# A change to a kernel

A Trainium2 kernel in Tile. Each change is traced through the code before it is run; then its result is given, and at the end why.

## The inputs

From the reference program:

~~~python
D_MODEL = 1024
BATCH = 1
SEQ = 256
DEPTH = 1
DEC_BATCH = 1
DEC_SEQ = 2048
PAST_LEN = 128
GLA_HEADS = 4
GLA_WIDTH = D_MODEL // 2
GLA_DV = GLA_WIDTH // GLA_HEADS
GLA_DK = GLA_DV // 2
GLA_KWIDTH = GLA_HEADS * GLA_DK
GLA_GATE_RANK = 16
GLA_GATE_TAU = 16.0
GLA_CHUNK = 64
SGU_HEADS = 4
SGU_WIDTH = D_MODEL // 4
SGU_HEAD_DIM = SGU_WIDTH // SGU_HEADS
SGU_CHUNK = 128
POOL_WINDOWS = (2, 4, 8, 16)
POOL_GROUPS = len(POOL_WINDOWS)
POOL_WIDTH = D_MODEL // 4
POOL_GROUP_DIM = POOL_WIDTH // POOL_GROUPS
MIX_WIDTH = GLA_WIDTH + SGU_WIDTH + POOL_WIDTH
D_FF = ((8 * D_MODEL // 3 + 127) // 128) * 128
EPS = 1e-6
IN_PARTS = (GLA_KWIDTH, GLA_KWIDTH, GLA_WIDTH, GLA_WIDTH, 2 * GLA_GATE_RANK,
            SGU_WIDTH, SGU_WIDTH, POOL_WIDTH)
IN_WIDTH = sum(IN_PARTS)
IN_SPLITS = tuple(int(s) for s in np.cumsum(IN_PARTS)[:-1])
kernel_name = "hybrid_gla_sgu_pool_encoder"
_first_inputs = setup_inputs
_narrow_inputs = setup_inputs
~~~

The reference program's inputs, by name, type and shape:

~~~text
x_prompt: float32 [1, 256, 1024]
x_sample: float32 [1, 2048, 1024]
norm1_g: float32 [1, 1024]
w_in: float32 [1, 1024, 2336]
gla_gate_w2: float32 [1, 2, 16, 256]
gla_gate_b: float32 [1, 2, 256]
gla_norm_g: float32 [1, 512]
sgu_ln_g: float32 [1, 256]
sgu_ln_b: float32 [1, 256]
sgu_w: float32 [1, 4, 128, 128]
sgu_b: float32 [1, 4, 128]
pool_w: float32 [1, 4, 64, 64]
pool_scale: float32 [1, 256]
w_o: float32 [1, 1024, 1024]
norm2_g: float32 [1, 1024]
w_ffn_in: float32 [1, 1024, 5632]
conv_w: float32 [1, 3, 2816]
conv_b: float32 [1, 2816]
w_ffn_out: float32 [1, 2816, 1024]
norm_f: float32 [1024]
~~~

## The kernel

This version passes the check below. Parts that the changes do not touch are left out, as marked.

~~~python
import heapq
from contextlib import ExitStack
import numpy as np
import concourse.bass as bass
import concourse.tile as tile
from concourse import mybir
from concourse._compat import with_exitstack
F32 = mybir.dt.float32
F32R = mybir.dt.float32r
U8 = mybir.dt.uint8
AF = mybir.ActivationFunctionType
ALU = mybir.AluOpType
PSUM = bass.MemoryType.PSUM
DRAM = bass.MemoryType.DRAM
P = 128
D = 1024
KD = D // P
S_SAMPLE = 2048
S_PROMPT = 256
T = S_SAMPLE + S_PROMPT
NT = T // P
DFF = 2816
NJ = DFF // P
EPS = 1e-6
W1C = 1312
W2C = 1024
NRAW = 4
NAO = 10
NSR = 4
NTMP = 15
G1 = (0, 512, 896, 1312)
PARTS = (3, 3, 4, 4, 4, 4)
NU = max(PARTS)
CW = 292
C_ID = 0
C_TF = 128
C_TB = 256
C_MF = 384
C_MB = 512
C_CI = 640
C_IW = 642
C_EL = 644
C_ER = 660
C_N = 676
V_G1 = 0
V_SO = 8
V_G2 = 16
V_NF = 24
V_SB = 32
V_CW = 36
V_CB = V_CW + 3 * NJ
V_N = V_CB + NJ
CH = 288
BLOCKS = [
# ... lines 55 to 58 left out
SUPERS = [(12, 4), (8, 4), (16, 2), (4, 4), (0, 4)]
class Pipe:
    def __init__(self):
        self.pos, self.n, self.heap = 0, 0, []
    def add(self, gen, delay=0):
        self.n += 1
        heapq.heappush(self.heap, (self.pos + delay, self.n, gen))
    def step(self):
        at, n, gen = heapq.heappop(self.heap)
        try:
            d = next(gen)
        except StopIteration:
            return
        heapq.heappush(self.heap, (max(at, self.pos) + d, n, gen))
    def tick(self):
        self.pos += 1
        while self.heap and self.heap[0][0] <= self.pos:
            self.step()
    def flush(self):
        while self.heap:
            self.step()
@with_exitstack
def trunk(ctx: ExitStack, tc: tile.TileContext, xT, wa, wb, gw2, gb, rows, wsT, plw, wo, w1, w2, vec, cst, yT):
    nc = tc.nc
    V, SC, GP, TE, SY = nc.vector, nc.scalar, nc.gpsimd, nc.tensor, nc.sync
    const = ctx.enter_context(tc.tile_pool(name="const", bufs=1))
    rawp = ctx.enter_context(tc.tile_pool(name="rawp", bufs=NRAW, side="right"))
    psp = ctx.enter_context(tc.tile_pool(name="psp", bufs=1, space=PSUM))
    dr = ctx.enter_context(tc.tile_pool(name="dr", bufs=1, space=DRAM))
    ctx.enter_context(tc.manual_schedule(engines={mybir.EngineType.PE}))
    def ps(name):
        return psp.tile([P, 512], F32, tag="ps", name=name, bufs=5)
    def pmt(name):
        return psp.tile([P, 512], F32, tag="pm", name=name, bufs=3)
    def rawt(name):
        return rawp.tile([P, 1024], F32, tag="raw", name=name)
    d_q = [dr.tile([P, 512], F32, name=f"dq{i}") for i in range(NT)]
    d_o = [dr.tile([P, 512], F32, name=f"do{i}") for i in range(NT)]
    d_e = [dr.tile([P, 512], F32, name=f"de{i}") for i in range(NT)]
    d_c = [dr.tile([P, 2, 2, P], F32, name=f"dc{i}") for i in range(NT)]
    d_w = [dr.tile([P, KD, P], F32, name=f"dw{c}") for c in range(KD)]
    d_x = {s: dr.tile([P, KD, n * P], F32, name=f"dx{s}") for s, n in SUPERS}
    cs = const.tile([P, C_N], F32, name="cs")
    vc = const.tile([P, V_N], F32, name="vc")
    ident = cs[:, C_ID:C_ID + P]
    tri = const.tile([P, 2, P], F32R, name="tri")
    msk = const.tile([P, 2, P], U8, name="msk")
    ones = const.tile([P, P], F32, name="ones")
    V.memset(ones, 1.0)
    mhalf = const.tile([P, 8], F32, name="mhalf")
    V.memset(mhalf, -0.5)
    rr = const.tile([P, NT], F32, name="rr")
    rh = const.tile([P, NT], F32, name="rh")
    cc = const.tile([P, NT, 4], F32, name="cc")
    r2 = const.tile([P, NT], F32, name="r2")
    def split(hi, lo, src, scale=None, eng=None):
        if scale is None:
            SC.activation(hi, src, AF.Copy)
            (eng or V).tensor_tensor(out=lo, in0=src, in1=hi.bitcast(F32), op=ALU.subtract)
        else:
            SC.activation(hi, src, AF.Copy, scale=scale)
            V.scalar_tensor_tensor(out=lo, in0=src, scalar=scale, in1=hi.bitcast(F32),
                                   op0=ALU.mult, op1=ALU.subtract)
    def mm3(out, lh, ll, rhs_h, rhs_l, first, last):
        TE.matmul(out, lh, rhs_h, start=first, stop=False)
        TE.matmul(out, lh, rhs_l, start=False, stop=False)
        TE.matmul(out, ll, rhs_h, start=False, stop=last)
    h4 = lambda t_: t_.rearrange("p (h d) -> p h d", h=4)
    v4 = lambda t_: t_.rearrange("p (h e d) -> p h e d", h=4, e=2)
    pipe = Pipe()
    SC.preload_act_table_set("natural_log_exp_and_others")
    pre = {}
    def pool(name, bufs, side=None):
        return tc.alloc_tile_pool(name=name, bufs=bufs, side=side, reuse_waits="tile")
    xpool = pool("xpool", 2)
    if True:
# ... lines 135 to 138 left out
        wh = [wp.tile([P, 2, W1C], F32R, name=f"wk{k}") for k in range(KD)]
        XW = 16 + P
        PAD = 8
        xs, post = {}, {}
        def load1(i):
            xt = xpool.tile([P, KD, P], F32, tag="xt", name="xt")
            SY.dma_start(out=xt, in_=xT[i])
            xs[i] = [xt]
        def prep1(i):
            xt = xs[i][0]
            xh = xpool.tile([P, KD, P], F32R, tag="xh", name="xh")
            xl = xpool.tile([P, KD, P], F32R, tag="xl", name="xl")
            split(xh, xl, xt)
            sq = sp.tile([P, KD, P], F32, tag="sq", name="sq", bufs=1)
            SC.activation(sq, xt, AF.Square)
            GP.tensor_tensor(out=sq[:, 0:4], in0=sq[:, 0:4], in1=sq[:, 4:8], op=ALU.add)
            GP.tensor_tensor(out=sq[:, 0:2], in0=sq[:, 0:2], in1=sq[:, 2:4], op=ALU.add)
            GP.tensor_tensor(out=sq[:, 0], in0=sq[:, 0], in1=sq[:, 1], op=ALU.add)
            xs[i] = (xh, xl, sq)
        load1(0)
        SY.dma_start(out=vc, in_=vec)
        HW1 = W1C // 2
        for k in range(KD):
            for a in range(2):
                raw = rawt("rawa")
                SY.dma_start(out=raw[:, 0:HW1], in_=wa[k][:, a * HW1:(a + 1) * HW1])
                split(wh[k][:, 0, a * HW1:(a + 1) * HW1], wh[k][:, 1, a * HW1:(a + 1) * HW1], raw[:, 0:HW1],
                      vc[:, V_G1 + k:V_G1 + k + 1])
            if k == 0:
                prep1(0)
                load1(1)
            if k == 1:
                prep1(1)
        SY.dma_start(out=cs, in_=cst)
        V.tensor_copy(tri[:, 0, :], cs[:, C_TF:C_TF + P])
        V.tensor_copy(tri[:, 1, :], cs[:, C_TB:C_TB + P])
# ... lines 175 to 179 left out
        SY.dma_start(out=zr[96:98, 0:512], in_=gb)
        zw = sp.tile([98, 512], F32R, name="zw", bufs=1)
        SC.activation(zw, zr[:, 0:512], AF.Copy)
        V.tensor_tensor(out=zw[32:64], in0=zr[32:64, 0:512], in1=zw[32:64].bitcast(F32), op=ALU.subtract)
        zl = sp.tile([98, 512], F32R, tag="qd", name="zl", bufs=1)
        V.tensor_tensor(out=zl[96:98], in0=zr[96:98, 0:512], in1=zw[96:98].bitcast(F32), op=ALU.subtract)
        SY.dma_start(out=zw[97:98].bitcast(F32), in_=zl[97:98].bitcast(F32))
        pw = sp.tile([P, 2, P], F32, name="pw", bufs=1)
        SY.dma_start(out=pw, in_=plw)
        NZ = 2
        af = [sp.tile([P, 512], F32, name=f"af{i}", bufs=1) for i in range(NZ)]
        ab = [sp.tile([P, 512], F32, name=f"ab{i}", bufs=1) for i in range(NZ)]
        for t_ in af + ab:
            GP.memset(t_, 0.0)
        lrs = [sp.tile([98, P], F32R, name=f"lrs{i}", bufs=1) for i in range(NZ)]
        for t_ in lrs:
            GP.memset(t_[96:98].bitcast(F32), 1.0)
        def stat1(i):
            pss = ps("pss")
            TE.matmul(pss[:, 0:1], xs[i][2][:, 0], ones[:, 0:1], start=True, stop=True)
            ms = sp.tile([P, 1], F32, tag="ms", name="ms")
            V.tensor_scalar(out=ms, in0=pss[:, 0:1], scalar1=1.0 / D, scalar2=EPS, op0=ALU.mult, op1=ALU.add)
            GP.tensor_tensor(out=rr[:, i:i + 1], in0=ms, in1=mhalf[:, 0:1], op=ALU.pow)
            GP.tensor_scalar(out=rh[:, i:i + 1], in0=rr[:, i:i + 1], scalar1=0.5, scalar2=None, op0=ALU.mult)
        def evac1(i, p1, pm, g):
            c0, c1 = G1[g], G1[g + 1]
            SC.activation(p1[:, c0:c1], pm[g][:, 0:c1 - c0], AF.Copy, scale=rr[:, i:i + 1])
        def main1(tiles):
            p1 = {i: sp.tile([P, W1C], F32, tag="p1", name="p1", bufs=3) for i in tiles}
            pm = {i: [(ps if n else pmt)(f"pm{g}") for g in range(3)] for n, i in enumerate(tiles)}
            def mm(i, k, g):
                xh, xl, _ = xs[i]
                c0, c1 = G1[g], G1[g + 1]
                mm3(pm[i][g][:, 0:c1 - c0], xh[:, k], xl[:, k], wh[k][:, 0, c0:c1], wh[k][:, 1, c0:c1], k == 0, k == KD - 1)
                pipe.tick()
# ... lines 215 to 237 left out
        def post1(i, p1):
# ... lines 239 to 243 left out
            lr3 = sp.tile([P, 3, 32], F32, tag="lr3", name="lr3", bufs=1)
# ... lines 245 to 252 left out
            xp = sp.tile([P, 2, 2 * PAD + P], F32, tag="xp", name="xp", bufs=3)
# ... lines 254 to 257 left out
            e1 = sp.tile([P, 512], F32, tag="e1", name="e1", bufs=1)
# ... lines 259 to 261 left out
            la = sp.tile([P, 512], F32, tag="la", name="la", bufs=1)
            V.scalar_tensor_tensor(out=la, in0=pz, scalar=0.0, in1=e1, op0=ALU.min, op1=ALU.subtract)
            lah = sp.tile([P, 512], F32R, tag="lah", name="lah", bufs=1)
            lal = sp.tile([P, 512], F32R, tag="lal", name="lal", bufs=1)
# ... lines 266 to 287 left out
            qd = sp.tile([P, 512], F32, tag="qd", name="qd", bufs=1)
            kd = sp.tile([P, 512], F32, tag="kd", name="kd", bufs=1)
            SC.activation(qd, pg, AF.Exp)
            SC.activation(kd, pg, AF.Exp, scale=-1.0)
            ee = sp.tile([P, 4, 2], F32, tag="ee", name="ee")
# ... lines 293 to 306 left out
            qT = sp.tile([P, 512], F32, tag="qT", name="qT")
            kT = sp.tile([P, 512], F32, tag="kT", name="kT", bufs=1)
# ... lines 309 to 315 left out
            if not last_of:
                nx = sp.tile([P, 512], F32, tag="sx", name="sx")
# ... lines 318 to 336 left out
            at = sp.tile([P, 512], F32, tag="at", name="at", bufs=1)
# ... lines 338 to 342 left out
            os_ = sp.tile([P, 512], F32, tag="os", name="os", bufs=1)
            SC.activation(os_, po, AF.Copy)
            GP.dma_start(out=d_o[i], in_=os_)
        def pool_tile(i, xp, first, last):
            W = 2 * PAD + P
            s2 = sp.tile([P, 2, W], F32, tag="s2", name="s2", bufs=1)
            s4 = sp.tile([P, 2, W], F32, tag="s4", name="s4", bufs=1)
            s8 = sp.tile([P, W], F32, tag="s8", name="s8", bufs=1)
            s16 = sp.tile([P, W], F32, tag="s16", name="s16", bufs=1)
# ... lines 352 to 355 left out
            dd = sp.tile([P, 2, P], F32, tag="dd", name="dd", bufs=1)
# ... lines 357 to 366 left out
            co = sp.tile([P, 2, 2, P], F32R, tag="co", name="co", bufs=1)
# ... lines 368 to 398 left out
    if True:
# ... lines 400 to 403 left out
        wh = [wp.tile([P, 2, W2C], F32R, name=f"vk{k}") for k in range(KD)]
        ws = wp.tile([P, 4, P], F32, name="ws")
        rw = wp.tile([P, 512], F32, name="rw")
        xs, ld = {}, {}
        ready = pipe.pos + 34
        def hold(d):
            return max(d, ready - pipe.pos)
        def load2(i):
            xt = xpool.tile([P, KD, P], F32, tag="xt", name="xt2")
            SY.dma_start(out=xt, in_=xT[i])
            first_of, last_of = i in (0, 16), i in (15, 17)
            sl = sp2.tile([P, 512], F32, tag="sl", name="sl", bufs=3)
# ... lines 416 to 423 left out
            qT = sp2.tile([P, 512], F32, tag="qT", name="qT2")
            SY.dma_start(out=qT, in_=d_q[i])
            oi = sp2.tile([P, 512], F32, tag="oi", name="oi")
            SY.dma_start(out=oi, in_=d_o[i])
            xh = xpool.tile([P, KD, P], F32R, tag="xh", name="xh2")
            xl = xpool.tile([P, KD, P], F32R, tag="xl", name="xl2")
# ... lines 430 to 438 left out
        def gla2(i, box):
# ... lines 440 to 444 left out
            sq = sp2.tile([P, 512], F32, tag="sq", name="sq2", bufs=1)
            SC.activation(sq, oi, AF.Square)
            so = sp2.tile([P, 4], F32, tag="so", name="so")
# ... lines 448 to 454 left out
        def sgu2(i, pm, get, t0):
            uv = sp2.tile([P, 512], F32, tag="uv", name="uv")
            SC.activation(uv, pm, AF.Gelu_apprx_tanh, scale=rr[:, i:i + 1])
            bs = sp2.tile([P, 8], F32, tag="bs", name="bs")
            V.bn_stats(out=bs[:, 0:6], in_=uv[:, 256:512])
            mv = sp2.tile([P, 2], F32, tag="mv", name="mv")
# ... lines 461 to 463 left out
            vn = sp2.tile([P, 256], F32, tag="vn", name="vn")
# ... lines 465 to 467 left out
            V.tensor_tensor(out=vn, in0=vn, in1=rw[:, 256:512], op=ALU.add)
            yield 8
            pb = ps("pb")
            for h in range(4):
                TE.matmul(pb[:, h * 64:(h + 1) * 64], ws[:, h], vn[:, h * 64:(h + 1) * 64], start=True, stop=True)
            for h in range(4):
                V.scalar_tensor_tensor(out=uv[:, h * 64:(h + 1) * 64], in0=pb[:, h * 64:(h + 1) * 64],
                                       scalar=vc[:, V_SB + h:V_SB + h + 1], in1=uv[:, h * 64:(h + 1) * 64],
                                       op0=ALU.add, op1=ALU.mult)
            yield hold(4)
            mh, ml = get()
            pt = ps("ptu")
            for b in range(2):
                TE.transpose(pt[:, b * P:(b + 1) * P], uv[:, b * P:(b + 1) * P], ident)
            split(mh[:, 4:6, t0:t0 + P], ml[:, 4:6, t0:t0 + P], pt[:, 0:256].rearrange("p (b t) -> p b t", t=P))
        def gate2(i, pm, box, get, t0):
            oi, so = ld[i][2], box["so"]
            th = sp2.tile([P, 512], F32, tag="th", name="th")
            SC.activation(th, pm, AF.Tanh, scale=rh[:, i:i + 1])
            V.scalar_tensor_tensor(out=th, in0=th, scalar=1.0, in1=pm, op0=ALU.add, op1=ALU.mult)
            for h in range(4):
                V.scalar_tensor_tensor(out=th[:, h * P:(h + 1) * P], in0=oi[:, h * P:(h + 1) * P],
                                       scalar=so[:, h:h + 1], in1=th[:, h * P:(h + 1) * P], op0=ALU.mult, op1=ALU.mult)
            yield hold(6)
            mh, ml = get()
            pt = ps("ptg")
            for b in range(4):
                TE.transpose(pt[:, b * P:(b + 1) * P], th[:, b * P:(b + 1) * P], ident)
            split(mh[:, 0:4, t0:t0 + P], ml[:, 0:4, t0:t0 + P], pt.rearrange("p (b t) -> p b t", t=P))
        def pool2(i, get, t0):
            mh, ml = get()
            SY.dma_start(out=mh[:, 6:8, t0:t0 + P].bitcast(F32), in_=d_c[i][:, 0])
            SY.dma_start(out=ml[:, 6:8, t0:t0 + P].bitcast(F32), in_=d_c[i][:, 1])
            return
            yield
        def main2(i, n, get, t0):
            pipe.add(pool2(i, get, t0), hold(6))
            xh, xl = xs[i]
            box = {}
            pipe.add(gla2(i, box), 2)
            pm = [pmt(f"qm{g}") for g in range(2)]
            def mm(k, g):
                mm3(pm[g], xh[:, k], xl[:, k], wh[k][:, 0, g * 512:(g + 1) * 512], wh[k][:, 1, g * 512:(g + 1) * 512],
                    k == 0, k == KD - 1)
                pipe.tick()
            if n == 0:
                for k in range(KD):
                    for g in (1, 0):
                        mm(k, g)
                pipe.add(sgu2(i, pm[1], get, t0))
            else:
                for k in range(KD):
                    mm(k, 1)
                pipe.add(sgu2(i, pm[1], get, t0))
                for k in range(KD):
                    mm(k, 0)
            pipe.add(gate2(i, pm[0], box, get, t0))
        def wo_load(c):
            raw = rawt("rawp")
            rv = raw.rearrange("p (k n) -> p k n", k=KD)
            SY.dma_start(out=rv, in_=d_w[c])
            oh = box2["o"].tile([P, KD, P], F32R, tag="oh", name="oh")
            ol = box2["o"].tile([P, KD, P], F32R, tag="ol", name="ol")
            split(oh, ol, rv)
            return oh, ol
        def xr_load(s, m, c):
            xr = box2["o"].tile([P, 4, P], F32, tag="xr", name="xr")
            SY.dma_start(out=xr[:, 0:m], in_=xT[s:s + m, :, c].rearrange("i p t -> p i t"))
            return xr
        def stat2(s, m, acc):
            pn = ps("pn2")
            for q in range(m):
                TE.matmul(pn[:, q:q + 1], acc[:, q * P:(q + 1) * P], ones[:, 0:1], start=True, stop=True)
            V.tensor_scalar(out=r2[:, s:s + m], in0=pn[:, 0:m], scalar1=1.0 / D, scalar2=EPS, op0=ALU.mult, op1=ALU.add)
            GP.tensor_tensor(out=r2[:, s:s + m], in0=r2[:, s:s + m], in1=mhalf[:, 0:m], op=ALU.pow)
            return
            yield
        def out2(s, m, get, between=None):
            mh, ml = get()
            n = m * P
            acc = box2["acc"].tile([P, 512], F32, tag="acc", name="acc", bufs=1)
            nxt = wo_load(0), xr_load(s, m, 0)
            for c in range(KD):
                (oh, ol), xr = nxt
                if c + 1 < KD:
                    nxt = wo_load(c + 1), xr_load(s, m, c + 1)
                pw_ = pmt("pw")
                for k in range(KD):
                    mm3(pw_[:, 0:n], oh[:, k], ol[:, k], mh[:, k, 0:n], ml[:, k, 0:n], k == 0, k == KD - 1)
                    if between is not None:
                        pipe.tick()
                xf = xr.rearrange("p a t -> p (a t)")[:, 0:n]
                V.tensor_tensor(out=xf, in0=pw_[:, 0:n], in1=xf, op=ALU.add)
                GP.dma_start(out=d_x[s][:, c], in_=xf)
                if c == 0:
                    SC.activation(acc[:, 0:n], xf, AF.Square)
                else:
                    sq = box2["acc"].tile([P, 512], F32, tag="asq", name="asq", bufs=1)
                    SC.activation(sq[:, 0:n], xf, AF.Square)
                    GP.tensor_tensor(out=acc[:, 0:n], in0=acc[:, 0:n], in1=sq[:, 0:n], op=ALU.add)
            pipe.add(stat2(s, m, acc), 12)
        box2 = {}
        def getter(s):
            def get():
                if "o" not in box2:
                    s1p.release()
                    box2["acc"] = pool("accp", 2, "right")
                    box2["o"] = pool("s2o", 2, "right")
                if s not in box2:
                    box2[s] = tuple(box2["o"].tile([P, KD, 512], F32R, tag=f"m{a}", name=f"m{a}", bufs=1) for a in "hl")
                return box2[s]
            return get
        seq = [(s, m, i) for s, m in SUPERS for i in reversed(range(s, s + m))]
        load2(seq[0][2])
        for k in range(KD):
            if k not in pre:
                pre[k] = rawt("rawb")
                SY.dma_start(out=pre[k], in_=wb[k])
            split(wh[k][:, 0], wh[k][:, 1], pre[k], vc[:, V_G1 + k:V_G1 + k + 1])
        SY.dma_start(out=ws, in_=wsT)
        SY.dma_start(out=rw, in_=rows.partition_broadcast(P))
        due = None
        for n, (s, m, i) in enumerate(seq):
            if i == s + m - 1:
                get = getter(s)
            if n + 1 < len(seq):
                load2(seq[n + 1][2])
            main2(i, n, get, (i - s) * P)
            if due is not None:
                out2(*due)
                due = None
            if i == s:
                due = (s, m, get)
        pipe.flush()
        s2p.release()
        w2p.release()
        xpool.release()
    if True:
# ... lines 606 to 608 left out
        def tmp(name):
            return ft.tile([P, CW], F32, tag="t", name=name, bufs=NTMP)
        def cols_of(segs):
            col, out = 0, []
            for (base, S, s0, n) in segs:
                out.append((col, base, S, s0 - 1, s0 + n + 1))
                col += n + 2
            return col, out
        def load_cols(dst, segs, ks, zero):
            for (col, base, S, lo, hi) in cols_of(segs)[1]:
                if lo < 0:
                    zero(dst[:, :, col:col + 1])
                if hi > S:
                    zero(dst[:, :, col + hi - 1 - lo:col + hi - lo])
                for s, m in SUPERS:
                    a, e = max(lo, s * P - base, 0), min(hi, (s + m) * P - base, S)
                    if a < e:
                        o = base - s * P
                        SY.dma_start(out=dst[:, :, col + a - lo:col + e - lo], in_=d_x[s][:, ks, o + a:o + e])
        def zero(ap):
            GP.memset(ap, 0.0)
        def hprep(blk, box):
            w = max(cols_of(segs)[0] for segs in blk)
            rb = []
            for q, segs in enumerate(blk):
                dg = tmp("dg")
                n, cols = cols_of(segs)
                if n < w:
                    zero(dg[:, n:w])
                for (col, base, S, lo, hi) in cols:
                    if lo < 0:
                        zero(dg[:, col:col + 1])
                    if hi > S:
                        zero(dg[:, col + hi - 1 - lo:col + hi - lo])
                    t = max(lo, 0)
                    while t < min(hi, S):
                        i, r = divmod(base + t, P)
                        e = min(t + P - r, hi, S)
                        GP.tensor_scalar(out=dg[:, col + t - lo:col + e - lo], in0=ident[:, r:r + e - t],
                                        scalar1=r2[:, i:i + 1], scalar2=None, op0=ALU.mult)
                        t = e
                rb.append(dg)
            xs = {}
            def fetch(kk):
                for q, segs in enumerate(blk):
                    n = cols_of(segs)[0]
                    for a in range(2):
                        t = tmp("xs").rearrange("p (k n) -> p k n", k=1)
                        if n < w:
                            zero(t[:, :, n:w])
                        load_cols(t, segs, slice(kk + 4 * a, kk + 4 * a + 1), zero)
                        xs[kk, a, q] = t[:, 0, 0:w]
            fetch(0)
            yield 14
            for q in range(2):
                pr = ps("pr")
                TE.matmul(pr[:, 0:w], ones, rb[q][:, 0:w], start=True, stop=True)
                rb[q] = tmp("rb")
                SC.activation(rb[q][:, 0:w], pr[:, 0:w], AF.Copy)
            yield box["wait"]
            B = {n: fb.tile([P, 2, 4, CW], F32R, tag=n, name=n) for n in ("B11", "T2", "T1", "T3", "B21", "T4", "B22")}
            box["B"], box["w"] = B, w
            def put(n, kk, src, eng=None):
                split(B[n][:, 0, kk, 0:w], B[n][:, 1, kk, 0:w], src, eng=eng)
            for kk in range(4):
                if kk < 3:
                    fetch(kk + 1)
                h = {}
                for q in range(2):
                    for a in range(2):
                        k = kk + 4 * a
                        h[a, q] = xs.pop((kk, a, q))
                        V.scalar_tensor_tensor(out=h[a, q], in0=h[a, q], scalar=vc[:, V_G2 + k:V_G2 + k + 1],
                                               in1=rb[q][:, 0:w], op0=ALU.mult, op1=ALU.mult)
                t1, t2, t3, t4 = (tmp(f"t{n}")[:, 0:w] for n in (1, 2, 3, 4))
                V.tensor_tensor(out=t1, in0=h[0, 1], in1=h[0, 0], op=ALU.subtract)
                put("B11", kk, h[0, 0])
                GP.tensor_tensor(out=t2, in0=h[1, 1], in1=t1, op=ALU.subtract)
                GP.tensor_tensor(out=t3, in0=h[1, 1], in1=h[0, 1], op=ALU.subtract)
                put("T2", kk, t2, GP)
                put("T1", kk, t1)
                GP.tensor_tensor(out=t4, in0=h[1, 0], in1=t2, op=ALU.subtract)
                put("T3", kk, t3, GP)
                put("B21", kk, h[1, 0])
                put("T4", kk, t4, GP)
                put("B22", kk, h[1, 1])
                yield 14
        fw = {}
        rw1 = {}
        def loadw1(j):
            ra, ru = rawt("rawa").rearrange("p (k n) -> p k n", k=KD), rawt("rawu").rearrange("p (k n) -> p k n", k=KD)
            SY.dma_start(out=ra, in_=w1[j][:, 0])
            SY.dma_start(out=ru, in_=w1[j][:, 1])
            rw1[j] = ra, ru
        def prepw1(j):
            ra, ru = rw1.pop(j)
            A = {}
            def op(n, src, eng=None):
                A[n] = fa.tile([P, 2, 4, P], F32R, tag="ao", name=n, bufs=NAO)
                split(A[n][:, 0], A[n][:, 1], src, eng=eng)
            def comb(n, a, b, o):
                t = fa.tile([P, 4, P], F32, tag="sr", name=n, bufs=NSR)
                GP.tensor_tensor(out=t, in0=a, in1=b, op=o)
                return t
            op("A11", ra[:, 0:4])
            s1 = comb("S1", ru[:, 0:4], ru[:, 4:8], ALU.add)
            s2 = comb("S2", s1, ra[:, 0:4], ALU.subtract)
            op("S2", s2, GP)
            op("S1", s1, GP)
            s3 = comb("S3", ra[:, 0:4], ru[:, 0:4], ALU.subtract)
            op("S3", s3, GP)
            op("A12", ra[:, 4:8])
            op("A22", ru[:, 4:8])
            s4 = comb("S4", ra[:, 4:8], s2, ALU.subtract)
            op("S4", s4, GP)
            fw[j] = A
        def ffn1(j, box, us):
            A, B, w = fw.pop(j), box["B"], box["w"]
            no = w - 2
            def prod(bank, a, b, start):
                for kk in range(4):
                    st = start and kk == 0
                    o, ah, al, bh, bl = bank[:, 0:w], A[a][:, 0, kk], A[a][:, 1, kk], B[b][:, 0, kk, 0:w], B[b][:, 1, kk, 0:w]
                    TE.matmul(o, ah, bh, start=st, stop=False, skip_group_check=True)
                    TE.matmul(o, ah, bl, start=False, stop=False, skip_group_check=True)
                    TE.matmul(o, al, bh, start=False, stop=kk == 3, skip_group_check=True)
                    pipe.tick()
            def add(out, a, b):
                V.tensor_tensor(out=out, in0=a, in1=b, op=ALU.add)
            pA, pB, pC = ps("fA")[:, 0:CW], ps("fB")[:, 0:CW], pmt("fC")[:, 0:CW]
            e1, e6, u3 = tmp("e1")[:, 0:w], tmp("e6")[:, 0:w], tmp("u3")[:, 0:w]
            prod(pA, "A11", "B11", True)
            SC.activation(e1, pA[:, 0:w], AF.Copy)
            prod(pB, "S2", "T2", True)
            add(e6, pB[:, 0:w], e1)
            prod(pC, "S1", "T1", True)
            prod(pB, "S3", "T3", False)
            add(u3, pB[:, 0:w], e1)
            add(u3, pC[:, 0:w], u3)
            prod(pA, "A12", "B21", False)
            cw = lambda e: vc[:, V_CW + e * NJ + j:V_CW + e * NJ + j + 1]
            out = []
            def gate(a, up):
                t0 = tmp("t0")[:, 0:no]
                SC.activation(t0, a[:, 1:1 + no], AF.Identity, scale=cw(1), bias=vc[:, V_CB + j:V_CB + j + 1])
                V.scalar_tensor_tensor(out=t0, in0=a[:, 0:no], scalar=cw(0), in1=t0, op0=ALU.mult, op1=ALU.add)
                V.scalar_tensor_tensor(out=t0, in0=a[:, 2:2 + no], scalar=cw(2), in1=t0, op0=ALU.mult, op1=ALU.add)
                SC.activation(t0, t0, AF.Silu)
                V.tensor_tensor(out=t0, in0=t0, in1=up[:, 1:1 + no], op=ALU.mult)
                uh = fu.tile([P, CW - 2], F32R, tag="uh", name="uh", bufs=2 * NU + 2)
                ul = fu.tile([P, CW - 2], F32R, tag="ul", name="ul", bufs=2 * NU + 2)
                split(uh[:, 0:no], ul[:, 0:no], t0)
                out.append((uh, ul))
            prod(pB, "A22", "T4", False)
            add(e1, pB[:, 0:w], e1)
            gate(pA, e1)
            prod(pC, "S4", "B22", False)
            add(e6, pC[:, 0:w], e6)
            gate(e6, u3)
            us[j] = out
        gw = {}
        def prepw2(j0, n, c):
            rv = fu.tile([P, NU, P], F32, tag="rg", name="rg", bufs=2)[:, 0:n]
            SY.dma_start(out=rv, in_=w2[c][:, j0:j0 + n])
            gh = fu.tile([P, NU, P], F32R, tag="gh", name="gh", bufs=2)
            gl = fu.tile([P, NU, P], F32R, tag="gl", name="gl", bufs=2)
            split(gh[:, 0:n], gl[:, 0:n], rv)
            gw[j0, c] = gh, gl
        def ffn2(j0, n, c, sel, xs, us, no):
            gh, gl = gw.pop((j0, c))
            for q in sel:
                x2 = xs[q]
                py = pmt("py")
                for k in range(n):
                    uh, ul = us[j0 + k][q]
                    mm3(py[:, 0:no], gh[:, k], gl[:, k], uh[:, 0:no], ul[:, 0:no], k == 0, k == n - 1)
                    pipe.tick()
                V.tensor_tensor(out=x2[:, c, 1:1 + no], in0=py[:, 0:no], in1=x2[:, c, 1:1 + no], op=ALU.add)
        def load2f(segs, q, w):
            x2 = fu.tile([P, KD, CW], F32, tag=f"x2{q}", name="x2")
            n = cols_of(segs)[0]
            if n < w:
                zero(x2[:, :, n:w])
            load_cols(x2, segs, slice(0, KD), zero)
            return x2
        def finish(blk, q, xs, no, wait, gap=0, nxt=None):
            x2 = xs[q]
            acc = tmp("acc")[:, 0:no]
            SC.activation(acc, x2[:, 0, 1:1 + no], AF.Square)
            for k in range(1, KD):
                if gap:
                    yield gap
                s = tmp("sq")[:, 0:no]
                SC.activation(s, x2[:, k, 1:1 + no], AF.Square)
                V.tensor_tensor(out=acc, in0=acc, in1=s, op=ALU.add)
            yield wait
            starts = list(range(0, no - P + 1, P)) + [no - P]
            pn = ps("pn")
            nb = len(starts)
            for b, c0 in enumerate(starts):
                TE.matmul(pn[:, b:b + 1], acc[:, c0:c0 + P], ones[:, 0:1], start=True, stop=True)
            r = ft.tile([P, 4], F32, tag="rt", name="rt", bufs=2)
            V.tensor_scalar(out=r[:, 0:nb], in0=pn[:, 0:nb], scalar1=1.0 / D, scalar2=EPS, op0=ALU.mult, op1=ALU.add)
            GP.tensor_tensor(out=r[:, 0:nb], in0=r[:, 0:nb], in1=mhalf[:, 0:nb], op=ALU.pow)
            dg = tmp("dg")
            for b, c0 in enumerate(starts):
                n = min(P, no - b * P)
                GP.tensor_scalar(out=dg[:, b * P:b * P + n], in0=ident[:, P - n:P], scalar1=r[:, b:b + 1], scalar2=None, op0=ALU.mult)
            yield 20 if gap else 8
            pr = ps("pr")
            TE.matmul(pr[:, 0:no], ones, dg[:, 0:no], start=True, stop=True)
            if gap:
                rb = tmp("rb")
                SC.activation(rb[:, 0:no], pr[:, 0:no], AF.Copy)
                pr = rb
            for k in range(KD):
                if gap:
                    yield gap
                V.scalar_tensor_tensor(out=x2[:, k, 1:1 + no], in0=x2[:, k, 1:1 + no], scalar=vc[:, V_NF + k:V_NF + k + 1],
                                       in1=pr[:, 0:no], op0=ALU.mult, op1=ALU.mult)
                if k % 4 == 3:
                    for (col, base, S, lo, hi) in cols_of(blk[q])[1]:
                        SY.dma_start(out=yT[:, k - 3:k + 1, base + lo + 1:base + hi - 1], in_=x2[:, k - 3:k + 1, col + 1:col + hi - lo - 1])
            if nxt is not None:
                nxt()
        starts = [sum(PARTS[:q]) for q in range(len(PARTS))]
        box = {"wait": 1}
        pipe.add(hprep(BLOCKS[0], box), 1)
        loadw1(0)
        prepw1(0)
        out2(*due, between=pipe)
        pipe.flush()
        box2["o"].release()
        box2["acc"].release()
        fu = pool("fu", 1)
        loadw1(1)
        xs = {q: load2f(segs, q, box["w"]) for q, segs in enumerate(BLOCKS[0])}
        for bi, blk in enumerate(BLOCKS):
            final = bi == len(BLOCKS) - 1
            us = {}
            todo = list(range(NJ))
            no = box["w"] - 2
            nbox = {"wait": 22}
            for q, n in enumerate(PARTS):
                j0 = starts[q]
                lastq = q == len(PARTS) - 1
                while todo and todo[0] < min(j0 + n + 1, NJ):
                    j = todo.pop(0)
                    if j + 1 < NJ or not final:
                        prepw1((j + 1) % NJ)
                    if j + 2 < NJ or not final:
                        loadw1((j + 2) % NJ)
                    if j == NJ - 1 and not final:
                        pipe.add(hprep(BLOCKS[bi + 1], nbox))
                    if j == min(j0 + n, NJ - 1):
                        prepw2(j0, n, 0)
                        prepw2(j0, n, 1)
                    ffn1(j, box, us)
                jobs = [(c, (0, 1)) for c in range(KD)]
                if lastq and final:
                    jobs = [(c, (0, 1)) for c in range(2)] + [(c, (e,)) for e in (0, 1) for c in range(2, KD)]
                for t_, (c, sel) in enumerate(jobs):
                    ffn2(j0, n, c, sel, xs, us, no)
                    if t_ + 2 < len(jobs):
                        prepw2(j0, n, jobs[t_ + 2][0])
                    if lastq and final and c == KD - 1:
                        pipe.add(finish(blk, sel[0], xs, no, 8))
            if final:
                pipe.flush()
            else:
                nx = {}
                for q in range(2):
                    def nxt(q=q, nx=nx, segs=BLOCKS[bi + 1][q], w=nbox["w"]):
                        nx[q] = load2f(segs, q, w)
                    pipe.add(finish(blk, q, xs, no, 20, 2, nxt), 2 + 16 * q)
                xs, box = nx, nbox
        for p_ in (fu, fa, ft, fb):
            p_.release()
def _consts():
    c = np.zeros((P, C_N), np.float32)
    t = np.arange(P)
    c[:, C_ID:C_ID + P] = np.eye(P)
    s, i = t[:, None], t[None, :]
    c[:, C_TF:C_TF + P] = (1.0 * ((i >= 64) & (s >= 64) & (s <= i)) - 1.0 * ((i < 64) & (s > i) & (s < 64))) / 16.0
    c[:, C_TB:C_TB + P] = (1.0 * ((i < 64) & (s >= i) & (s < 64)) - 1.0 * ((i >= 64) & (s >= 64) & (s < i))) / 16.0
# ... lines 894 to 909 left out
def kernel(**inputs):
# ... lines 911 to 937 left out
    cols = [g["norm1_g"][0].reshape(KD, P).T, so.reshape(KD, P).T, g["norm2_g"][0].reshape(KD, P).T,
            g["norm_f"].reshape(KD, P).T, g["sgu_b"][0].T]
# ... lines 940 to 944 left out
    args = [nc.dram_tensor(f"in_{n}", a.shape, mybir.dt.from_np(a.dtype), kind="ExternalInput").ap() for n, a in arrays.items()]
    y = nc.dram_tensor("out_y", (P, KD, T), F32, kind="ExternalOutput").ap()
# ... lines 947 to 954 left out
~~~

## The check

Each version is built for the chip and then run in the instruction-level simulator with its race detector on. The run must end, and the outputs must be finite and agree with the reference within bounds. A version can fail by a data race, a semaphore race, a deadlock, NaN or inf, wrong values, a read of memory that it has not written, or a refusal by the build. The simulator fills memory that was never written with NaN and refuses most reads of bytes that still belong to an earlier tile. Tile gives a tile its slot at its first write; tiles of one tag take their slots in the order in which the code first writes them, while other ready work may be reordered; a deadlock over slots is found when the kernel is built.

## Change 1, to the kernel above

~~~diff
--- before.py
+++ after.py
@@ -28,6 +28,7 @@
 NAO = 10
 NSR = 4
 NTMP = 15
+AB = dict(acc=2, sq=3)
 G1 = (0, 512, 896, 1312)
 PARTS = (3, 3, 4, 4, 4, 4)
 NU = max(PARTS)
@@ -98,6 +99,7 @@
     d_c = [dr.tile([P, 2, 2, P], F32, name=f"dc{i}") for i in range(NT)]
     d_w = [dr.tile([P, KD, P], F32, name=f"dw{c}") for c in range(KD)]
     d_x = {s: dr.tile([P, KD, n * P], F32, name=f"dx{s}") for s, n in SUPERS}
+    d_h = {s: dr.tile([P, KD, n * P], F32, name=f"dh{s}") for s, n in SUPERS}
     cs = const.tile([P, C_N], F32, name="cs")
     vc = const.tile([P, V_N], F32, name="vc")
     ident = cs[:, C_ID:C_ID + P]
@@ -534,18 +536,48 @@
             xr = box2["o"].tile([P, 4, P], F32, tag="xr", name="xr")
             SY.dma_start(out=xr[:, 0:m], in_=xT[s:s + m, :, c].rearrange("i p t -> p i t"))
             return xr
-        def stat2(s, m, acc):
+        def stat2(s, m, acc, width, alloc):
             pn = ps("pn2")
+            per = width // P
             for q in range(m):
-                TE.matmul(pn[:, q:q + 1], acc[:, q * P:(q + 1) * P], ones[:, 0:1], start=True, stop=True)
+                o = q % per * P
+                TE.matmul(pn[:, q:q + 1], acc[q // per][:, o:o + P], ones[:, 0:1], start=True, stop=True)
             V.tensor_scalar(out=r2[:, s:s + m], in0=pn[:, 0:m], scalar1=1.0 / D, scalar2=EPS, op0=ALU.mult, op1=ALU.add)
             GP.tensor_tensor(out=r2[:, s:s + m], in0=r2[:, s:s + m], in1=mhalf[:, 0:m], op=ALU.pow)
-            return
-            yield
+            rb = []
+            for o in range(0, m * P, width):
+                w = min(width, m * P - o)
+                dg = acc[o // width]
+                for q in range(w // P):
+                    i = s + o // P + q
+                    SC.activation(dg[:, q * P:(q + 1) * P], ident, AF.Copy, scale=r2[:, i:i + 1])
+                rb.append((o, w, dg))
+            yield 8
+            for o, w, dg in rb:
+                pr = ps("pr2")
+                TE.matmul(pr[:, 0:w], ones, dg[:, 0:w], start=True, stop=True)
+                SC.activation(dg[:, 0:w], pr[:, 0:w], AF.Copy)
+            pieces = [(c, o, w, dg) for o, w, dg in rb for c in range(KD)]
+            ahead = []
+            for n in range(len(pieces) + 1):
+                if n < len(pieces):
+                    c, o, w, dg = pieces[n]
+                    h = alloc("sq")
+                    SY.dma_start(out=h[:, 0:w], in_=d_x[s][:, c, o:o + w])
+                    ahead.append(h)
+                if n:
+                    c, o, w, dg = pieces[n - 1]
+                    h = ahead.pop(0)
+                    V.scalar_tensor_tensor(out=h[:, 0:w], in0=h[:, 0:w], scalar=vc[:, V_G2 + c:V_G2 + c + 1],
+                                           in1=dg[:, 0:w], op0=ALU.mult, op1=ALU.mult)
+                    SY.dma_start(out=d_h[s][:, c, o:o + w], in_=h[:, 0:w])
+                yield 6
         def out2(s, m, get, between=None):
             mh, ml = get()
             n = m * P
-            acc = box2["acc"].tile([P, 512], F32, tag="acc", name="acc", bufs=1)
+            width = 256
+            alloc = tmp if between else lambda name: box2["acc"].tile([P, 256], F32, tag=name, name=name, bufs=AB[name])
+            acc = [alloc("acc") for _ in range(0, n, width)]
             nxt = wo_load(0), xr_load(s, m, 0)
             for c in range(KD):
                 (oh, ol), xr = nxt
@@ -559,13 +591,15 @@
                 xf = xr.rearrange("p a t -> p (a t)")[:, 0:n]
                 V.tensor_tensor(out=xf, in0=pw_[:, 0:n], in1=xf, op=ALU.add)
                 GP.dma_start(out=d_x[s][:, c], in_=xf)
-                if c == 0:
-                    SC.activation(acc[:, 0:n], xf, AF.Square)
-                else:
-                    sq = box2["acc"].tile([P, 512], F32, tag="asq", name="asq", bufs=1)
-                    SC.activation(sq[:, 0:n], xf, AF.Square)
-                    GP.tensor_tensor(out=acc[:, 0:n], in0=acc[:, 0:n], in1=sq[:, 0:n], op=ALU.add)
-            pipe.add(stat2(s, m, acc), 12)
+                for a, o in zip(acc, range(0, n, width)):
+                    w = min(width, n - o)
+                    if c == 0:
+                        SC.activation(a[:, 0:w], xf[:, o:o + w], AF.Square)
+                    else:
+                        sq = alloc("sq")
+                        SC.activation(sq[:, 0:w], xf[:, o:o + w], AF.Square)
+                        GP.tensor_tensor(out=a[:, 0:w], in0=a[:, 0:w], in1=sq[:, 0:w], op=ALU.add)
+            pipe.add(stat2(s, m, acc, width, alloc), 12)
         box2 = {}
         def getter(s):
             def get():
@@ -614,7 +648,7 @@
                 out.append((col, base, S, s0 - 1, s0 + n + 1))
                 col += n + 2
             return col, out
-        def load_cols(dst, segs, ks, zero):
+        def load_cols(dst, segs, ks, src):
             for (col, base, S, lo, hi) in cols_of(segs)[1]:
                 if lo < 0:
                     zero(dst[:, :, col:col + 1])
@@ -624,30 +658,11 @@
                     a, e = max(lo, s * P - base, 0), min(hi, (s + m) * P - base, S)
                     if a < e:
                         o = base - s * P
-                        SY.dma_start(out=dst[:, :, col + a - lo:col + e - lo], in_=d_x[s][:, ks, o + a:o + e])
+                        SY.dma_start(out=dst[:, :, col + a - lo:col + e - lo], in_=src[s][:, ks, o + a:o + e])
         def zero(ap):
             GP.memset(ap, 0.0)
         def hprep(blk, box):
             w = max(cols_of(segs)[0] for segs in blk)
-            rb = []
-            for q, segs in enumerate(blk):
-                dg = tmp("dg")
-                n, cols = cols_of(segs)
-                if n < w:
-                    zero(dg[:, n:w])
-                for (col, base, S, lo, hi) in cols:
-                    if lo < 0:
-                        zero(dg[:, col:col + 1])
-                    if hi > S:
-                        zero(dg[:, col + hi - 1 - lo:col + hi - lo])
-                    t = max(lo, 0)
-                    while t < min(hi, S):
-                        i, r = divmod(base + t, P)
-                        e = min(t + P - r, hi, S)
-                        GP.tensor_scalar(out=dg[:, col + t - lo:col + e - lo], in0=ident[:, r:r + e - t],
-                                        scalar1=r2[:, i:i + 1], scalar2=None, op0=ALU.mult)
-                        t = e
-                rb.append(dg)
             xs = {}
             def fetch(kk):
                 for q, segs in enumerate(blk):
@@ -656,15 +671,9 @@
                         t = tmp("xs").rearrange("p (k n) -> p k n", k=1)
                         if n < w:
                             zero(t[:, :, n:w])
-                        load_cols(t, segs, slice(kk + 4 * a, kk + 4 * a + 1), zero)
+                        load_cols(t, segs, slice(kk + 4 * a, kk + 4 * a + 1), d_h)
                         xs[kk, a, q] = t[:, 0, 0:w]
             fetch(0)
-            yield 14
-            for q in range(2):
-                pr = ps("pr")
-                TE.matmul(pr[:, 0:w], ones, rb[q][:, 0:w], start=True, stop=True)
-                rb[q] = tmp("rb")
-                SC.activation(rb[q][:, 0:w], pr[:, 0:w], AF.Copy)
             yield box["wait"]
             B = {n: fb.tile([P, 2, 4, CW], F32R, tag=n, name=n) for n in ("B11", "T2", "T1", "T3", "B21", "T4", "B22")}
             box["B"], box["w"] = B, w
@@ -676,10 +685,7 @@
                 h = {}
                 for q in range(2):
                     for a in range(2):
-                        k = kk + 4 * a
                         h[a, q] = xs.pop((kk, a, q))
-                        V.scalar_tensor_tensor(out=h[a, q], in0=h[a, q], scalar=vc[:, V_G2 + k:V_G2 + k + 1],
-                                               in1=rb[q][:, 0:w], op0=ALU.mult, op1=ALU.mult)
                 t1, t2, t3, t4 = (tmp(f"t{n}")[:, 0:w] for n in (1, 2, 3, 4))
                 V.tensor_tensor(out=t1, in0=h[0, 1], in1=h[0, 0], op=ALU.subtract)
                 put("B11", kk, h[0, 0])
@@ -720,7 +726,7 @@
             op("A12", ra[:, 4:8])
             op("A22", ru[:, 4:8])
             s4 = comb("S4", ra[:, 4:8], s2, ALU.subtract)
-            op("S4", s4, GP)
+            op("S4", s4)
             fw[j] = A
         def ffn1(j, box, us):
             A, B, w = fw.pop(j), box["B"], box["w"]
@@ -789,7 +795,7 @@
             n = cols_of(segs)[0]
             if n < w:
                 zero(x2[:, :, n:w])
-            load_cols(x2, segs, slice(0, KD), zero)
+            load_cols(x2, segs, slice(0, KD), d_x)
             return x2
         def finish(blk, q, xs, no, wait, gap=0, nxt=None):
             x2 = xs[q]
@@ -813,7 +819,7 @@
             dg = tmp("dg")
             for b, c0 in enumerate(starts):
                 n = min(P, no - b * P)
-                GP.tensor_scalar(out=dg[:, b * P:b * P + n], in0=ident[:, P - n:P], scalar1=r[:, b:b + 1], scalar2=None, op0=ALU.mult)
+                SC.activation(dg[:, b * P:b * P + n], ident[:, P - n:P], AF.Copy, scale=r[:, b:b + 1])
             yield 20 if gap else 8
             pr = ps("pr")
             TE.matmul(pr[:, 0:no], ones, dg[:, 0:no], start=True, stop=True)
@@ -832,12 +838,11 @@
             if nxt is not None:
                 nxt()
         starts = [sum(PARTS[:q]) for q in range(len(PARTS))]
-        box = {"wait": 1}
+        box = {"wait": 14}
         pipe.add(hprep(BLOCKS[0], box), 1)
         loadw1(0)
         prepw1(0)
         out2(*due, between=pipe)
-        pipe.flush()
         box2["o"].release()
         box2["acc"].release()
         fu = pool("fu", 1)
@@ -848,7 +853,7 @@
             us = {}
             todo = list(range(NJ))
             no = box["w"] - 2
-            nbox = {"wait": 22}
+            nbox = {"wait": 30}
             for q, n in enumerate(PARTS):
                 j0 = starts[q]
                 lastq = q == len(PARTS) - 1
~~~

### Trace

1. The diff, hunk by hunk.
 - `AB = dict(acc=2, sq=3)`: slot counts for two tags.
 - `d_h`: five new DRAM tiles, shaped like `d_x`.
 - `stat2`: takes a list `acc`, a width and an allocator. It still forms `r2`, then overwrites the `acc` tiles with diagonals, broadcasts them through PSUM tag `ps`, and scales `d_x` into `d_h` piece by piece, with a yield of 6 after each.
 - `out2`: `acc` becomes tiles 256 wide, and `sq` one tile per half. Both come from `box2["acc"]`, or from `tmp` when `between` is given.
 - `load_cols`: source becomes a parameter. `hprep` loses its diagonals, broadcast and scaling, and reads `d_h`.
 - `op("S4", s4)`: subtraction moves from GpSimd to Vector. In `finish`, the diagonal moves to ScalarE.
 - `box` wait 14, `nbox` wait 30, and the `pipe.flush()` after the last `out2` is removed.

2. Names and operands. `alloc = tmp if between else lambda ...` evaluates `tmp` only when `between` is given. The only such call is `out2(*due, between=pipe)`, after `def tmp`, so the name is bound. `Pipe` defines no length, so the object is true. A `tmp` tile has 292 columns and covers 256. `load_cols` still calls `zero`, which is now the enclosing function and is defined before any call. These close.

3. Engine legality. `SC.activation(dg..., ident, AF.Copy, scale=r2[:, i:i + 1])` has a per-partition scale, which the Trainium skill's ScalarE page allows as a `[128,1]` pointer operand. `pr[:, 0:w]` with w at most 256 takes 1 KiB of a 2 KiB bank. The `S4` subtraction reads and writes SBUF on Vector. No operand here is refused.

4. Slices in `stat2`. Width 256 gives `per` = 2. For m = 4, q = 0..3 reads `acc[0]` columns 0 and 128, then `acc[1]` columns 0 and 128. The diagonals cover the same columns, so each column is written before it is read. For m = 2 there is one tile. The indices agree.

5. How long does `stat2` live in the pipe? `pipe.add(stat2(...), 12)` starts it 12 ticks after `out2`. The first `yield 8` puts the broadcast at tick 20, where n = 0 of the piece loop also runs. For m = 4 there are 2 × 8 = 16 pieces, so n runs 0..16, and step n falls at tick 20 + 6n. The last scaling (piece 15, at n = 16) is traced at tick 116. `Pipe.step` pushes with `max(at, self.pos) + d`, so nothing makes it earlier.

6. How many ticks separate two `out2` calls in the second phase? `out2(*due)` passes no `between`, so it ticks zero times. Each `main2` calls `mm` 16 times, one tick each. `out2` for super 12 follows `main2` of n = 4, the first tile of super 8. `out2` for super 8 follows `main2` of n = 8, the first tile of super 16. Between them run n = 5, 6, 7, 8, which is 64 ticks. Parts of `load2` are left out, but its printed shape is a plain load and nothing printed ticks there.

7. State at the second `out2` (super 8). By tick 64 the first `stat2` has run n = 7 (tick 62). Pieces 0..6 have been scaled. The tile `h` of piece 7 is loaded and waiting in `ahead`. Steps n = 8..16 are not yet in the code stream. They include the scaling of piece 7, which reads the first old `acc` tile, and of pieces 8..15, which read the second through `in1=dg[:, 0:w]`.

8. Does the new `out2` find slots for `acc`? Tag `acc` has 2 slots in `box2["acc"]`, and both hold super 12's tiles. A tile's release depends on all its accessors, including those traced later. The new first writes are `SC.activation(a[:, 0:w], xf[:, o:o + w], AF.Square)` at c = 0.
 - The first old tile needs only piece 7's scaling. Its `h` already has a slot and its data, so that instruction can be scheduled early. One slot can come free.
 - The second old tile needs the scaling of pieces 8..15, so it needs `h` tiles of tag `sq` for each.

9. Can pieces 8..15 be scheduled ahead? Their `h` tiles share tag `sq` with the squares of the new `out2`. The code writes those squares first: c = 1..7 times two halves, 14 tiles. Tiles of one tag are first written in code order, so `h` of piece 8 must follow all 14.

10. Running those 14 with 3 slots. Squares of the first half (a = 0) are consumed by `GP.tensor_tensor(out=a[:, 0:w], in0=a[:, 0:w], in1=sq[:, 0:w], op=ALU.add)` and released, since the first new `acc` can be placed. Squares of the second half need the second new `acc`, which has no slot. The c = 1, c = 2 and c = 3 second-half squares each hold a `sq` slot with their add waiting. After c = 3 all three slots are held, and the c = 4 squares cannot be placed.

11. The cycle then closes. The second new `acc` waits for the second old `acc`. That tile waits for pieces 8..15. Piece 8's `h` waits behind the fourteen squares in tag `sq`. Those squares wait for adds on the second new `acc`. Should the scheduler not advance piece 7 either, the block arrives sooner. No reordering of other ready work helps, because the order inside a tag is fixed.

12. Does anything drain the first `stat2` earlier? The only `pipe.flush()` of this phase follows the whole tile loop. The earlier form kept one `acc` slot safely, because the old `stat2` finished at tick 12, well inside 64. The added 104 ticks break that.

13. Remaining places. `hprep(BLOCKS[0])` with wait 14 fetches at tick 1, sets `box["B"]` and `box["w"]` at tick 15, and traces kk = 0..3 at 15, 29, 43 and 57. All lie inside the last `out2`'s 64 ticks, so `box["w"]` exists without the flush. `BLOCKS` is left out, so whether a later block reads `d_h[0]` before the last `stat2` has written it cannot be settled here. It would be met later in any case.

14. Weighing. The slot cycle at `out2` for super 8 rests on printed counts: 116 ticks of life against 64 between calls, two `acc` slots and three `sq` slots. It holds on every schedule and would be found while the kernel is built, before any value is computed. The forecast is a deadlock over the slots of `acc` and `sq`.

Verdict before the run: it deadlocks (chance of passing: 4 in 100).

### Result

The version deadlocked.

~~~text
DeadlockException: Deadlock detected!
Tile qT2_6015 (needed by I-6016, InstDMACopy from kernel.py::427) is waiting for a slot of tag 'qT' of pool 's2' (bufs=2); all of that tag's slots are held by qT2_5408, qT2_5870.
Tile sl_6463 (needed by I-6464, InstDMACopy from kernel.py::421) is waiting for a slot of tag 'sl' (without tag= or offset=, a tile's tag is its name) of pool 's2' (bufs=3); all of that tag's slots are held by sl_5405, sl_5867, sl_6012.
Tile xh2_6019 (needed by I-6021, InstActivation from kernel.py::118) is waiting for a slot of tag 'xh' of pool 'xpool' (bufs=2); all of that tag's slots are held by xh2_5412, xh2_5874.
Tile xt2_6610 (needed by I-6611, InstDMACopy from kernel.py::415) is waiting for a slot of tag 'xt' of pool 'xpool' (bufs=2); all of that tag's slots are held by xt2_6010, xt2_6461.
Tile oi_6017 (needed by I-6018, InstDMACopy from kernel.py::429) is waiting for a slot of tag 'oi' (without tag= or offset=, a tile's tag is its name) of pool 's2' (bufs=2); all of that tag's slots are held by oi_5410, oi_5872.
Tile acc_5540 (needed by I-5585, InstActivation from kernel.py::597) is waiting for a slot of tag 'acc' (without tag= or offset=, a tile's tag is its name) of pool 'accp' (bufs=2); all of that tag's slots are held by acc_4681, acc_5539.
Tile xr_5715 (needed by I-5716, InstDMACopy from kernel.py::537) is waiting for a slot of tag 'xr' (without tag= or offset=, a tile's tag is its name) of pool 's2o' (bufs=2); all of that tag's slots are held by xr_5547, xr_5674.
Tile sq_5744 (needed by I-5745, InstActivation from kernel.py::600) is waiting for a slot of tag 'sq' (without tag= or offset=, a tile's tag is its name) of pool 'accp' (bufs=3); all of that tag's slots are held by sq_5624, sq_5665, sq_5706.
Tile qm1_5883 (needed by I-5884, InstMatmult from kernel.py::125) is waiting for a slot of tag 'pm' of pool 'psp' (bufs=3); all of that tag's slots are held by pw_5758, pw_5799, pw_5832.
[cut]
~~~

## Trying a fix

Step 11 found this cycle. The second new accumulator, acc_5540, waits on acc_4681 (likely super 12's second) and acc_5539. Square sq_5744 waits on sq_5624, sq_5665 and sq_5706, as in step 10. One cure is that the scaling that frees the `acc` slots outpaces the next `out2`; the other lines are likely downstream. The message is cut.

~~~diff
--- before.py
+++ after.py
@@ -572,5 +572,5 @@
                                            in1=dg[:, 0:w], op0=ALU.mult, op1=ALU.mult)
                     SY.dma_start(out=d_h[s][:, c, o:o + w], in_=h[:, 0:w])
-                yield 6
+                yield 1
         def out2(s, m, get, between=None):
             mh, ml = get()
~~~

Step n now falls at tick 20 + n, so super 12 finishes at 36, before 64. Super 8 has only 32 ticks before super 16's out2, but piece 7 is scaled at 28, freeing the one slot that super 16 needs; the rest ends at 36. No memory is added. Slots of tag t in the last out2, the removed flush and the left-out BLOCKS could still hide a second fault, though the counts look sufficient. Chance of passing: 77 in 100.

The patched version passed the check.

The run confirms that `yield 1` lets the build finish and the outputs agree; the patched version was not run on a chip. The patch cures the fault. It gives up the wide spacing of the scalings, 16 ticks for 16 pieces instead of 96, and leaves `acc` and `sq` shared. Super 8's piece 7 is scaled only four ticks before super 16's `out2`. The forecast's doubts about tag `t`, the removed flush and the left-out `BLOCKS` brought no failure.

## Why change 1 failed

The deciding rule is the check's stated one, that tiles of one tag are first written in code order; besides, a tile's release depends on all its accessors. The protection before was that the old `stat2` ended at tick 12, inside even the shortest gap between calls, and that the squares of `out2` had a tag, `asq`, that `stat2` did not use.

On a chip. The build stops while the instructions are being ordered, so no program exists and nothing reaches a chip.

The trace in hindsight. The forecast was right, and by the real cause. Steps 5 to 11 decided it, and the message confirms steps 8 and 10. Step 6 rests partly on the left-out lines of `load2`, in taking them to add no ticks. Its 64 ticks are the gap before super 8's `out2`; the gap before super 16's, which the trace did not need, is 32. Step 13 left the reading of `d_h[0]` open because `BLOCKS` is not printed; the patched version passed with those reads in place, so no read of unwritten `d_h` occurred there. No second fault showed.

To carry over. When a delayed generator keeps reading a tile, compare the ticks until its last read with the ticks until that tag's slots are needed again, at each gap between calls and with the number of slots that the next call needs: super 8's last piece is scaled at tick 36, after super 16's `out2` at tick 32, and this holds because that call needs one `acc` slot, which piece 7 frees. Then check whether the reads that would free the slot need tiles of a tag whose earlier tiles in code order wait for that same slot.
